# A change to a kernel

A Trainium2 kernel in raw Bass for eight cores. Each change is traced through the code before it is run; then its result is given, and at the end why.

## The inputs

From the reference program:

~~~python
D_MODEL = 1024
BATCH = 16
SEQ = 2048
DEPTH = 2
DEC_BATCH = 8
DEC_SEQ = 32
PAST_LEN = 2048
CHUNK = 64
W_ATTN = D_MODEL // 4
W_CONV = D_MODEL // 4
W_GMLP = D_MODEL // 4
W_POOL = D_MODEL // 4
MIX_WIDTH = W_ATTN + W_CONV + W_GMLP + W_POOL
HEAD_DIM = 64
N_Q_HEADS = W_ATTN // HEAD_DIM
N_KV_HEADS = 2
Q_PER_KV = N_Q_HEADS // N_KV_HEADS
KV_WIDTH = N_KV_HEADS * HEAD_DIM
WINDOW = 128
WINDOW_CHUNKS = WINDOW // CHUNK
ROPE_THETA = 500000.0
ROT_DIM = HEAD_DIM // 4
CONV_WIDTH = 3
GMLP_CHUNK = 128
GMLP_GROUPS = 4
GMLP_GROUP_DIM = W_GMLP // GMLP_GROUPS
POOL_WINDOWS = (2, 4, 8, 16)
POOL_GROUP_DIM = W_POOL // len(POOL_WINDOWS)
POOL_HIST = max(POOL_WINDOWS) - 1
D_FF = 2816
FFN_CONV_WIDTH = 3
NORM_EPS = 1e-6
PROJ_WIDTH = W_ATTN + 2 * KV_WIDTH + 3 * W_CONV + 2 * W_GMLP + W_POOL
kernel_name = 'hybrid_streaming_encoder_step'
def setup_inputs(seed: int = 0) -> dict:
    key = jax.random.key(seed)
    ks = jax.random.split(key, 24)
    f32 = jnp.float32
    def nrm(k, shape, s):
        return jax.random.normal(k, shape, f32) * s
    return {
        'x_prompt': nrm(ks[0], (BATCH, SEQ, D_MODEL), 1.0),
        'x_sample': nrm(ks[1], (DEC_BATCH, DEC_SEQ, D_MODEL), 1.0),
        'cache_attn_k': nrm(ks[2], (DEC_BATCH, DEPTH, WINDOW, N_KV_HEADS, HEAD_DIM), 1.0),
        'cache_attn_v': nrm(ks[3], (DEC_BATCH, DEPTH, WINDOW, N_KV_HEADS, HEAD_DIM), 1.0),
        'state_conv': nrm(ks[4], (DEC_BATCH, DEPTH, CONV_WIDTH - 1, W_CONV), 1.0),
        'state_pool': nrm(ks[5], (DEC_BATCH, DEPTH, POOL_HIST, W_POOL), 1.0),
        'state_ffn_conv': nrm(ks[6], (DEC_BATCH, DEPTH, FFN_CONV_WIDTH - 1, 2 * D_FF), 1.0),
        'g_mix': 1.0 + nrm(ks[7], (DEPTH, D_MODEL), 0.01),
        'w_in': nrm(ks[8], (DEPTH, D_MODEL, PROJ_WIDTH), D_MODEL ** -0.5),
        'attn_sink': nrm(ks[9], (DEPTH, N_Q_HEADS), 0.5),
        'conv_w': nrm(ks[10], (DEPTH, CONV_WIDTH, W_CONV), CONV_WIDTH ** -0.5),
        'gmlp_ln_g': 1.0 + nrm(ks[11], (DEPTH, W_GMLP), 0.01),
        'gmlp_ln_b': nrm(ks[12], (DEPTH, W_GMLP), 0.01),
        'gmlp_w': nrm(ks[13], (DEPTH, GMLP_GROUPS, GMLP_CHUNK, GMLP_CHUNK), GMLP_CHUNK ** -0.5),
        'gmlp_b': nrm(ks[14], (DEPTH, GMLP_GROUPS, GMLP_CHUNK), 0.01),
        'pool_w': nrm(ks[15], (DEPTH, len(POOL_WINDOWS), POOL_GROUP_DIM, POOL_GROUP_DIM), POOL_GROUP_DIM ** -0.5),
        'pool_scale': 1.0 + nrm(ks[16], (DEPTH, W_POOL), 0.01),
        'w_out': nrm(ks[17], (DEPTH, MIX_WIDTH, D_MODEL), MIX_WIDTH ** -0.5),
        'g_ffn': 1.0 + nrm(ks[18], (DEPTH, D_MODEL), 0.01),
        'w_up': nrm(ks[19], (DEPTH, D_MODEL, 2 * D_FF), D_MODEL ** -0.5),
        'ffn_conv_w': nrm(ks[20], (DEPTH, FFN_CONV_WIDTH, 2 * D_FF), FFN_CONV_WIDTH ** -0.5),
        'w_down': nrm(ks[21], (DEPTH, D_FF, D_MODEL), D_FF ** -0.5),
        'g_final': 1.0 + nrm(ks[22], (D_MODEL,), 0.01),
    }
~~~

## The kernel

This version passes the check below. Parts that the changes do not touch are left out, as marked.

~~~python
import numpy as np
from contextlib import ExitStack
import concourse.bass as bass
import concourse.mybir as mybir
from concourse.bass_utils import run_bass_kernel_spmd
F32 = mybir.dt.float32
BF16 = mybir.dt.bfloat16
AF = mybir.ActivationFunctionType
AX = mybir.AxisListType
ALU = mybir.AluOpType
NCORES = 8
D = 1024
SEQ = 2048
DEPTH = 2
# ... lines 15 to 17 left out
NJ = DFF // 128
HK = NJ // 2
# ... lines 20 to 22 left out
NUT = NJ
NDT = 16
NFT = NUT + NDT
# ... lines 26 to 35 left out
CHAIN = [(u, l) for g in range(4) for l in range(DEPTH) for u in (2 * g, 2 * g + 1)]
# ... lines 37 to 52 left out
def _prep_shared(inp):
# ... lines 54 to 70 left out
    wd = inp["w_down"].reshape(DEPTH, 2, HK, 128, 8, 128).transpose(0, 4, 1, 3, 2, 5)
    wd = np.ascontiguousarray(wd).reshape(DEPTH * NDT, 128, HK * 128)
# ... lines 73 to 123 left out
    def inc(self, *key):
        self.n += self.step
        assert key not in self.val, key
        self.val[key] = self.n
        return self.sem, self.step
# ... lines 129 to 143 left out
class Part:
    def __init__(self, i, x, m):
        u, l = CHAIN[i]
# ... lines 147 to 180 left out
def cast(i):
    return i in (0, 2)
class Engine:
# ... lines 184 to 190 left out
    first_tiles = m_load = f_load = f_store = m_store = io_load = end = piece
    def program(self):
        parts = self.c.parts
        self.setup()
        for s in range(NST + 2):
            mp = parts[s] if s < NST else []
            fp = parts[s - 1] if 1 <= s <= NST else []
            op = parts[s - 2] if s >= 2 and CHAIN[s - 2][1] == 1 else []
# ... lines 199 to 201 left out
            for d in range(NDT):
# ... lines 203 to 209 left out
    def slot_up(self, s, j, mp, fp, op):
# ... lines 211 to 218 left out
        if fp:
# ... lines 220 to 223 left out
            self.f_store(s, j)
# ... lines 225 to 303 left out
    def slot_down(self, s, d, mp, fp):
# ... lines 305 to 317 left out
        if fp:
            if d == 0 and len(fp) > 1:
                self.up(fp[1], NJ - 1)
            self.f_load(s, NUT + d + 3)
# ... lines 322 to 327 left out
        if fp:
# ... lines 329 to 334 left out
            self.f_store(s, NUT + d)
# ... lines 336 to 454 left out
class Places(Engine):
# ... lines 456 to 459 left out
    def io_load(self, s, j):
        c = self.c
        u = CHAIN[s][0]
# ... lines 463 to 487 left out
class TensorE(Engine):
# ... lines 489 to 701 left out
    def up(self, p, j):
        e, s, n = self.e, self.s, p.n
        e.wait_ge(*self.c.f_landed(p.i + 1, j))
        wt = self.c.f_tile(p.i + 1, j)
# ... lines 706 to 727 left out
    def down_first(self, p, d):
        self.down_part(p, d, 0, HK // 2)
    def down(self, p, d):
        if p.x:
            self.down_part(p, d, 0, HK // 2)
        self.down_part(p, d, HK // 2, HK).then_inc(*self.s.pe_ffn.inc("dn", *p.id, d))
    def down_part(self, p, d, k0, k1):
        e, s, n = self.e, self.s, p.n
        c, half = d // 2, d % 2
        e.wait_ge(*self.c.f_landed(p.i + 1, NUT + d))
        wt = self.c.f_tile(p.i + 1, NUT + d)
# ... lines 739 to 741 left out
        if c == 0:
            e.wait_ge(*s.pool_ffn.at("act", *p.id, half * HK + k1 - 1))
        for k in range(k0, k1):
            ins = e.matmul(b[:, 0:n], lhsT=wt[:, k * 128:(k + 1) * 128], rhs=p.act[:, half * HK + k, 0:n], start=half == 0 and k == 0, stop=half == 1 and k == HK - 1)
# ... lines 746 to 754 left out
class ScalarE(Engine):
# ... lines 756 to 833 left out
        before = self.c.conv_before(p, hf)
# ... lines 835 to 867 left out
        self.act(lnr[0:nt, 0:nb], lnr[0:nt, 0:nb], AF.Exp, scale=-0.5).then_inc(*s.act_mix.inc("lnr", *p.id))
    def pool_in(self, p, hf):
        e, s = self.e, self.s
        e.wait_ge(*s.pe_mix.at("P%d" % hf, *p.id))
        e.wait_ge(*s.dve_mix.at("ctail", hf, *p.id))
        if p.x:
            e.wait_ge(*s.dve_mix.at("pooled", hf, p.i, 0))
        self.act(self.m["pp"][:, hf, 15:15 + p.n], self.ps("P%d" % hf, *p.id)[:, 0:p.n], AF.Copy).then_inc(*s.act_mix.inc("P", hf, *p.id))
    def pool_out(self, p, hf):
        e, s = self.e, self.s
        e.wait_ge(*s.pe_mix.at("W", hf, *p.id))
        if hf == 0 and p.prev:
            e.wait_ge(*s.pe_mix.at("wo", *p.prev, 7))
        k = p.col(C_PSC, hf)
        self.act(p.mixT[:, 6 + hf, 0:p.n], self.ps("W", hf, *p.id)[:, 0:p.n], AF.Identity, scale=self.m["colt"][:, k:k + 1]).then_inc(*s.act_mix.inc("W", hf, *p.id))
    def exps(self, p, qb):
        e, s, nq, ne = self.e, self.s, 2 * p.qw, len(p.eos)
        wins = p.windows(qb)
        stat, ring = self.c.ring["ast"].buf(*p.id, qb), self.c.ring["Pn"]
        pn = ring.buf(*p.id, qb)
        e.wait_ge(*s.dve_mix.at("neg", *p.id, qb))
        for hh in range(2):
            key = p.id + (qb, hh)
            st = stat[:, hh]
            bv = self.ps("S", *key)[:].rearrange("p (e k) -> p e k", e=2)
            sc = C_IND + 2 * (p.l * 2 + hh) + (8 if p.sm else 0)
            self.act(st[0:nq, 0:ne, 0], st[0:nq, 0:ne, 1], AF.Exp, bias=self.m["colt"][0:nq, sc:sc + 1], scale=1.0).then_inc(*s.act_mix.inc("sink", *key))
            if ring.before(*p.id, qb):
                e.wait_ge(*s.pe_mix.at("T", *ring.before(*p.id, qb), hh))
            for eo in p.eos:
                w0, w1 = wins[eo]
                ins = self.act(pn[0:nq, eo, hh, w0:w1], bv[0:nq, eo, 0:w1 - w0], AF.Exp, bias=st[0:nq, eo, 1:2], scale=0.125, accum_out=st[0:nq, eo, 2:3])
            ins.then_inc(*s.act_mix.inc("S", *key))
    def turn(self, p, qb):
        e, s, nq = self.e, self.s, 2 * p.qw
        ring = self.c.ring["PT"]
        for hh in range(2):
            key = p.id + (qb, hh)
            pt = ring.buf(*key)
            e.wait_ge(*s.pe_mix.at("T", *key))
            if ring.before(*key):
                e.wait_ge(*s.pe_mix.at("O", *ring.before(*key)[:3]))
            bv = self.ps("T", *key)[:].rearrange("p (k e q) -> p k e q", k=2, e=2)
            if p.sm:
                self.act(pt[0:128, 0, 0, 0:nq], bv[0:128, 0, 0, 0:nq], AF.Copy)
                ins = self.act(pt[0:32, 1, 0, 0:nq], bv[0:32, 1, 0, 0:nq], AF.Copy)
            else:
                k0 = p.blocks(qb)[0]
                ins = self.act(pt[:, k0:2], bv[:, k0:2], AF.Copy)
            ins.then_inc(*s.act_mix.inc("T", *key))
    def history(self, p):
        if not p.last:
            self.e.wait_ge(*self.s.pe_mix.at("S", *p.id, 3, 1))
            self.act(p.kT[:, 0:128], p.kT[:, p.n:p.n + 128], AF.Copy).then_inc(*self.s.act_mix.inc("khist", *p.id))
    def up(self, p, j):
        e, s, m, n = self.e, self.s, self.m, p.n
        cc, ct = self.c.ring[p.cc], self.c.ring[p.ct1]
        c = cc.buf(*p.id, j)
        if cc.before(*p.id, j):
            e.wait_ge(*s.pool_ffn.at("act", *cc.before(*p.id, j)))
        for h in range(2):
            if h == 0:
                e.wait_ge(*s.pe_ffn.at("up", *p.id, j, 0 if j and not p.sm else 1))
            elif j and not p.sm:
                e.wait_ge(*s.pe_ffn.at("up", *p.id, j, 1))
            k = p.col(C_FCW) + (h * NJ + j) * 3 + 2
            self.act(c[:, h, 0:n], self.up_ps(p, j, h)[:, 0:n], AF.Identity, scale=m["colt"][:, k:k + 1]).then_inc(*s.act_ffn.inc("c", *p.id, j, h))
        if ct.before(*p.id, j):
            e.wait_ge(*s.pool_ffn.at("sum", *ct.before(*p.id, j)))
        k = p.col(C_FCW) + (NJ + j) * 3 + 1
        self.act(ct.buf(*p.id, j)[:, 0:n - 1], self.up_ps(p, j, 1)[:, 0:n - 1], AF.Identity, scale=m["colt"][:, k:k + 1]).then_inc(*s.act_ffn.inc("t1", *p.id, j))
        if j > 0:
            self.up_tail(p, j - 1)
    def up_tail(self, p, j):
        e, s, n = self.e, self.s, p.n
        c = self.c.ring[p.cc].buf(*p.id, j)
        if p.sm:
            e.wait_ge(*s.dve_ffn.at("hadd", *p.id, j))
        elif p.first:
            e.wait_ge(*s.dve_ffn.at("taps", *p.id, j, 0))
# ... lines 948 to 953 stand in the diff
        ss, r = f.buf(*p.id, tb)
        if f.before(*p.id, tb):
            e.wait_ge(*s.dve_fin.at("y", *f.before(*p.id, tb), 1))
        e.wait_ge(*s.pe_mix.at("P1", min(p.i + 1, NST - 1), 0))
        for half in range(2):
            e.wait_ge(*s.pe_fin.at(*p.id, tb, half))
            if self.c.y_before(p, tb):
                e.wait_ge(*s.act_fin.at("sq", *self.c.y_before(p, tb), half))
            b = self.ps("fin", *p.id, tb, half)
            self.act(self.c.parts[0][0].hnM[0:nt, 6 + half, :], b[0:nt, 0:512], AF.Square, scale=D ** -0.5, accum_out=ss[0:nt, half:half + 1]).then_inc(*s.act_fin.inc("sq", *p.id, tb, half))
class VectorE(Engine):
    def ps(self, *key):
        return self.m["ps"][self.c.bank[key]]
    def up_ps(self, p, j, h):
        b = self.ps("up", *p.id, j, h)
        return b[:, 256:512] if p.sm and h else b
    def setup(self):
        e, s, m = self.e, self.s, self.m
        e.memset(m["half"][:], -0.5).then_inc(*s.dve_mix.inc("half"))
        e.memset(m["ones"][:], 1.0).then_inc(*s.dve_mix.inc("ones"))
        for n in range(2):
            e.memset(m["Pn"][n][:], 0.0).then_inc(*s.dve_mix.inc("Pn0", n))
        e.wait_ge(*s.ld_const.at("ident"))
        e.tensor_copy(out=m["identb"][:], in_=m["ident"][:]).then_inc(*s.dve_mix.inc("identb"))
        e.wait_ge(*s.ld_const.at("colt"))
        sv = m["colt"][:, C_IND:C_IND + 16].rearrange("p (a b) -> p a b", b=2)
        e.tensor_scalar(out=sv[:, :, 1], in0=sv[:, :, 0], scalar1=-1.0, scalar2=None, op0=ALU.mult).then_inc(*s.dve_mix.inc("sinkneg"))
    def state_mix(self, p):
        e, s, m = self.e, self.s, self.m
        b = self.ps("stm", p.l)
        st = self.c.ring["io"].buf("stm%d" % p.l)
        e.wait_ge(*s.act_mix.at("stm", p.l))
        if p.prev:
            e.wait_ge(*s.pe_mix.at("O", *p.prev, 0))
        e.tensor_copy(out=m["sst"][:, 0:4], in_=b[:, 128:132])
        e.tensor_copy(out=m["sst"][:, 4:34], in_=b[:, 256:286])
        e.tensor_copy(out=m["vtms"][:, 0, :], in_=st[:, 128:256]).then_inc(*s.dve_mix.inc("stm", p.l))
    def state_ffn(self, p):
        e, s = self.e, self.s
        e.wait_ge(*s.pe_ffn.at("stf", p.l))
        if p.prev:
            e.wait_ge(*s.pe_state.at("f", *p.prev))
        e.tensor_copy(out=p.fh[:].rearrange("p t h j -> p (t h j)"), in_=self.ps("stf", p.l)[:, 0:88]).then_inc(*s.dve_ffn.inc("stf", p.l))
    def halo(self, p):
        if p.first:
            return
        e, s, m = self.e, self.s, self.m
        k = p.col(C_FCW)
        tap = m["colt"][:, k:k + 132].rearrange("p (h j t) -> p h j t", h=2, t=3)
        if p.prev:
            e.wait_ge(*s.pool_ffn.at("act", *p.prev, NJ - 1))
        if p.sm:
            e.wait_ge(*s.dve_ffn.at("stf", p.l))
        else:
            e.wait_ge(*s.dve_ffn.at("halo", *p.same, NJ - 1, 1))
        e.tensor_tensor(out=m["htmp"][:], in0=p.fh[:, 0], in1=tap[:, :, :, 0], op=ALU.mult).then_inc(*s.dve_ffn.inc("h0", *p.id))
        e.tensor_tensor(out=p.hcon[:, :, :, 0], in0=p.fh[:, 1], in1=tap[:, :, :, 1], op=ALU.mult).then_inc(*s.dve_ffn.inc("h1", *p.id))
        e.tensor_tensor(out=p.hcon[:, :, :, 1], in0=p.fh[:, 1], in1=tap[:, :, :, 0], op=ALU.mult).then_inc(*s.dve_ffn.inc("h2", *p.id))
        e.wait_ge(*s.dve_ffn.at("h1", *p.id))
        e.tensor_tensor(out=p.hcon[:, :, :, 0], in0=p.hcon[:, :, :, 0], in1=m["htmp"][:], op=ALU.add).then_inc(*s.dve_ffn.inc("hcon", *p.id))
    def norm_hn(self, p, kind, c):
        e, s, m, n = self.e, self.s, self.m, p.n
        hn = p.hnM if kind == "M" else p.hnF
        k = p.col(C_GMIX if kind == "M" else C_GFFN, c)
        if c == 0:
            e.wait_ge(*s.act_norm.at("rs", kind, *p.id))
            if kind == "M" and self.c.fin_in(p.i):
                e.wait_ge(*s.act_fin.at("sq", *self.c.fin_in(p.i), 1))
        e.scalar_tensor_tensor(out=hn[:, c, 0:n], in0=p.xT[:, c, 0:n], scalar=m["colt"][:, k:k + 1], in1=self.ps("norm", kind, *p.id)[:, 0:n], op0=ALU.mult, op1=ALU.mult).then_inc(*s.dve_norm.inc(kind, *p.id, c))
    def rope(self, p, name, dst, split):
        e, s, m, n = self.e, self.s, self.m, p.n
        b = self.ps(name, *p.id)
        a0, a1 = m["SC"][0], m["SC"][1]
        if self.c.rope_before(name, p):
            e.wait_ge(*s.dve_mix.at(*self.c.rope_before(name, p)))
        e.wait_ge(*s.pe_mix.at(name, *p.id))
        e.tensor_tensor(out=a0[:, 0:n], in0=b[:, 0:n], in1=p.ct[:, 0:n], op=ALU.mult).then_inc(*s.dve_mix.inc(name, "cos", *p.id))
        e.stream_shuffle(out=a1[:, 0:n], in_=b[:, 0:n], mask=SWAPM).then_inc(*s.dve_mix.inc(name, "shuf", *p.id))
        e.wait_ge(*s.dve_mix.at(name, "shuf", *p.id))
        e.tensor_tensor(out=a1[:, 0:n], in0=a1[:, 0:n], in1=p.st[:, 0:n], op=ALU.mult).then_inc(*s.dve_mix.inc(name, "sin", *p.id))
# ... lines 1034 to 1037 left out
        return e.tensor_tensor(out=dst, in0=a0, in1=a1, op=ALU.add)
    def proj_q(self, p, X):
# ... lines 1040 to 1050 left out
        dst = p.qab[:, 0, X * 32:X * 32 + 32] if p.sm else p.qab[:, 0:p.n // 64, X * 64:X * 64 + 64]
        self.rope(p, "Q%d" % X, dst, True).then_inc(*s.dve_mix.inc("Q%d" % X, "q", *p.id))
# ... lines 1053 to 1268 left out
class GpSimd(Engine):
# ... lines 1270 to 1304 left out
    def m_cast(self, i, k):
# ... lines 1306 to 1308 left out
        self.e.dma_start(out=c.m_tile(i, k)[:, :], in_=c.d["wm"][CHAIN[i][1] * NMT + k]).then_inc(*c.m_sig(i, k).inc("m", i, k))
    def m_load(self, i, k):
        if cast(i) and i:
            self.m_cast(i, k)
    def f_load(self, s, t):
        c = self.c
        s, t = (s + 1, t - NFT) if t >= NFT else (s, t)
        if s > NST or not cast(s - 1):
# ... lines 1317 to 1319 left out
        l = CHAIN[s - 1][1]
        src, n = (c.d["wu"][l * NUT + t], 2048) if t < NUT else (c.d["wd"][l * NDT + t - NUT], HK * 128)
        self.e.dma_start(out=c.f_tile(s, t)[:, 0:n], in_=src).then_inc(*c.f_sig(s, t).inc("f", s, t))
# ... lines 1323 to 1405 left out
    def up_tail(self, p, j):
        e, s, n = self.e, self.s, p.n
        c = self.c.ring[p.cc].buf(*p.id, j)
        if j == 0 and p.prev:
            e.wait_ge(*s.pe_ffn.at("dn", *p.prev, NDT - 1))
# ... lines 1411 to 1416 left out
class SyncE(Engine):
    STATE = {"k": "k", "v": "v", "c": "conv", "p": "pool", "f": "ffn"}
# ... lines 1419 to 1426 left out
        for half in range(2):
            self.io("xs%d" % half, c.d["x_s"][0][0:DEC_SEQ, half * 512:half * 512 + 512], DEC_SEQ, 512)
        self.io("stm0", c.d["st_m"][0], 128, 512)
    def io(self, key, src, rows, cols):
        e, c = self.e, self.c
        ring = c.ring["io"]
        k = key if isinstance(key, tuple) else (key,)
        if ring.before(*k):
            for w in c.io_used(*ring.before(*k)):
                e.wait_ge(*w)
        e.dma_start(out=ring.buf(*k)[0:rows, 0:cols], in_=src).then_inc(*self.s.ld_io[ring.slot(*k)].inc(*k))
    def tables(self, p):
        e, s, m, c = self.e, self.s, self.m, self.c
        if p.i == 0:
            e.wait_ge(*s.pe_mix.at("ld", 0, 0, 3, 1))
        else:
            e.wait_ge(*s.dve_mix.at("K", "sin", p.i - 1, 0))
        for z, t in enumerate((m["tabc"], m["tabs"])):
            e.dma_start(out=t[:, :], in_=c.d["tab_p"][z][:, p.t0:p.t0 + U]).then_inc(*s.ld_tab[z].inc(p.i))
        if p.i == 2:
            self.io("stm1", c.d["st_m"][1], 128, 512)
        if p.i == 0:
            e.wait_ge(*s.ld_const.at("colt"))
            for name, src in (("tsc", c.d["tab_s"][0]), ("tss", c.d["tab_s"][1])):
                if name == "tss":
                    e.wait_ge(*s.ld_const.at("tsc"))
                e.dma_start(out=m[name][:], in_=src).then_inc(*s.ld_const.inc(name))
    def proj_k(self, p):
        e, s, c = self.e, self.s, self.c
        if p.i == 0 and p.x == 0:
            e.wait_ge(*s.ld_const.at("tss"))
            e.dma_start(out=self.m["bct"][:], in_=c.d["bc"]).then_inc(*s.ld_const.inc("bct"))
            self.io("stf0", c.d["st_ffn"][0], 88, 128)
    def state_save(self, kind, p):
        e, s, d = self.e, self.s, self.c.d
        dst = d["o_s" + self.STATE[kind]][0][p.l] if p.sm else d["o_p" + self.STATE[kind]][p.b][p.l]
        rows = {"k": DEC_SEQ if p.sm else 128, "v": p.nt, "c": 4, "p": 30, "f": 88}[kind]
        ring = self.c.ring["stg"]
        e.wait_ge(*(s.dve_state if kind == "v" else s.act_state).at(kind, *p.id))
        e.dma_start(out=dst, in_=ring.buf(kind, *p.id)[0:rows, :]).then_inc(*s.st_stg[ring.slot(kind, *p.id)].inc(kind, *p.id))
    def value_ln(self, p, tb):
        if p.sm:
            self.e.wait_ge(*self.s.dve_mix.at("lnb", *p.id, tb))
            self.e.dma_start(out=self.c.d["o_sgv"][0][p.l], in_=self.m["gv"][0:p.nt, 0, :]).then_inc(*self.s.st_gv.inc(*p.id))
    def io_load(self, s, j):
        c = self.c
        u, _ = CHAIN[s]
        if s == 4 and j == 0:
            return self.io_x(u, j)
        return self.io_x(u, j)
    def io_x(self, u, j):
        c = self.c
        for k in c.io_pieces(j):
            tb, half = k // 2, k % 2
            r0 = u % 4 * U + tb * 128
            self.io(("x", u, k), c.d["x_p"][u // 4][r0:r0 + 128, half * 512:half * 512 + 512], 128, 512)
    def m_load(self, i, k):
        c = self.c
        if cast(i):
            return
        for w in c.m_free(i, k):
            self.e.wait_ge(*w)
        self.e.wait_ge(*c.m_stored(i, k))
        self.e.dma_start(out=c.m_tile(i, k)[:, :], in_=c.d["im_m"][CHAIN[i][1] * NMT + k]).then_inc(*c.m_sig(i, k).inc("m", i, k))
    def m_store(self, i, k):
        c = self.c
        if not cast(i):
            return
        self.e.wait_ge(*c.m_landed(i, k))
        self.e.dma_start(out=c.d["im_m"][CHAIN[i][1] * NMT + k], in_=c.m_tile(i, k)[:, :]).then_inc(*c.m_st(i, k).inc("m", i, k))
    def f_load(self, s, t):
        c = self.c
        s, t = (s + 1, t - NFT) if t >= NFT else (s, t)
        if s > NST or cast(s - 1):
            return
        for w in c.f_free(s, t):
            self.e.wait_ge(*w)
        self.e.wait_ge(*c.f_stored(s, t))
        l = CHAIN[s - 1][1]
        src, n = (c.d["im_u"][l * NUT + t], 2048) if t < NUT else (c.d["im_d"][l * NDT + t - NUT], HK * 128)
# ... lines 1507 to 1516 stand in the diff
        if p.i == 2:
            self.io("stf1", self.c.d["st_ffn"][1], 88, 128)
    def fin_y(self, p, tb):
        e, s, m, nt = self.e, self.s, self.m, p.nt
        dst = self.c.d["y_s"][0] if p.sm else self.c.d["y_p"][p.b]
        r0 = p.t0 + tb * 128
        for half in range(2):
            e.wait_ge(*s.dve_fin.at("y", *p.id, tb, half))
            e.dma_start(out=dst[r0:r0 + nt, half * 512:half * 512 + 512], in_=m["SC"][3 + half][0:nt, 0:512]).then_inc(*s.st_y[half].inc(*p.id, tb, half))
    def end(self):
        e, s = self.e, self.s
        for half in range(2):
            e.wait_ge(*s.st_y[half].at(NST - 1, 0, 3, half))
        for ring_sem in s.st_stg:
            e.wait_ge(ring_sem.sem, ring_sem.n)
        e.wait_ge(*s.st_gv.at(2, 1))
class Signals:
    pass
class Context:
    def __init__(self, m, d, s):
        self.m, self.d, self.s, self.bank = m, d, s, {}
        self.parts = [[Part(i, x, m) for x in range(final_x(i) + 1)] for i in range(NST)]
        self.ring = {"io": Ring(m["io"]), "sq": Ring(m["sq"]), "cc": Ring(m["cc"]), "ct": Ring(m["ct"]), "ccs": Ring(m["ccs"]), "cts": Ring(m["cts"]), "stg": Ring(m["stg"]),
                     "Pn": Ring(m["Pn"]), "On": Ring(m["On"]), "ast": Ring(m["ast"]), "PT": Ring(m["PT"]), "fin": Ring(m["fin"])}
        self.mring = [(0, k) for k in (0, 1, 2)] + [(i, k) for i in range(1, NST) for k in range(NMT)]
        self.fring = [("m", 0, k) for k in range(3, 7)] + [("f", s, t) for s in range(1, NST + 1) for t in range(NFT)]
        self.mat = {k: n for n, k in enumerate(self.mring)}
        self.fat = {k: n for n, k in enumerate(self.fring)}
    def part(self, i, x):
        return self.parts[i][x]
    def io_pieces(self, j):
        return range(0, 4) if j == 0 else range(2 * j + 2, min(2 * j + 4, 8))
    def stage(self, p, tb, half):
        if p.sm:
            return self.ring["io"].buf("xs%d" % half)
        if p.u == 0:
            return self.m["cc"][tb][:, half, :]
        return self.ring["io"].buf("x", p.u, 2 * tb + half)
    def io_sem(self, *key):
        return self.s.ld_io[self.ring["io"].slot(*key)].at(*key)
    def staged(self, p, tb, half):
        if p.sm:
            return self.io_sem("xs%d" % half)
        if p.u == 0:
            return self.s.ld_x0.at(tb, half)
        return self.io_sem("x", p.u, 2 * tb + half)
    def io_used(self, *key):
        s = self.s
        if key[0] == "x":
            return [s.pe_mix.at("ld", key[1], 0, key[2] // 2, key[2] % 2)]
        if key[0][:2] == "xs":
            return [s.pe_mix.at("ld", 0, 1, 0, int(key[0][2]))]
        if key[0][:3] == "stm":
            return [s.pe_mix.at("stm", int(key[0][3])), s.dve_mix.at("stm", int(key[0][3]))]
        return [s.pe_ffn.at("stf", int(key[0][3]))]
    def m_in_f(self, i, k):
        return i == 0 and 3 <= k < 7
    def m_in_act(self, i, k):
        return i == 0 and k >= 7
    def m_tile(self, i, k):
        if self.m_in_f(i, k):
            return self.m["wF"][k - 3]
        if self.m_in_act(i, k):
            return self.m["act"][0][:].rearrange("p j n -> p (j n)")[:, (k - 7) * 2048:(k - 6) * 2048]
        return self.m["wM"][self.mat[i, k] % 3]
    def m_sig(self, i, k):
        s = self.s
        if self.m_in_f(i, k):
            return s.fcast[k - 3]
        if self.m_in_act(i, k):
            return s.acast[k - 7]
        return (s.mcast if cast(i) else s.mload)[self.mat[i, k] % 3]
    def m_st(self, i, k):
        if self.m_in_f(i, k):
            return self.s.fstore[k - 3]
        return self.s.astore[k - 7] if self.m_in_act(i, k) else self.s.mstore[self.mat[i, k] % 3]
    def m_landed(self, i, k):
        return self.m_sig(i, k).at("m", i, k)
    def m_stored(self, i, k):
        i0 = 0 if CHAIN[i][1] == 0 else 2
        return self.m_st(i0, k).at("m", i0, k)
    def m_done(self, i, k):
        s, y = self.s, (i, final_x(i))
        if k in (5, 6):
            return s.pe_mix.at("V", *y, 0 if y[1] else 3)
        if k >= 8:
            return s.pe_mix.at("wo", *y, 2 * (k - 8) + 1)
        return s.pe_mix.at({0: "Q1", 1: "H0", 2: "B0", 3: "C1", 4: "U0", 7: "P1"}[k], *y)
    def m_free(self, i, k):
        if i == 0:
            return []
        before = self.mring[self.mat[i, k] - 3]
        return [self.m_done(*before)] + ([self.m_st(*before).at("m", *before)] if cast(before[0]) else [])
    def f_tile(self, s, t):
        return self.m["wF"][self.fat["f", s, t] % 4]
    def f_sig(self, s, t):
        return (self.s.fcast if cast(s - 1) else self.s.fload)[self.fat["f", s, t] % 4]
    def f_st(self, s, t):
        return self.s.fstore[self.fat["f", s, t] % 4]
    def f_landed(self, s, t):
        return self.f_sig(s, t).at("f", s, t)
    def f_stored(self, s, t):
        s0 = 1 if CHAIN[s - 1][1] == 0 else 3
        return self.f_st(s0, t).at("f", s0, t)
    def f_free(self, s, t):
        kind, i, k = self.fring[self.fat["f", s, t] - 4]
        if kind == "m":
            return [self.m_done(i, k), self.m_st(i, k).at("m", i, k)]
        y = (i - 1, final_x(i - 1))
        done = self.s.pe_ffn.at("up", *y, k, 1) if k < NUT else self.s.pe_ffn.at("dn", *y, k - NUT)
        return [done] + ([self.f_st(i, k).at("f", i, k)] if cast(i - 1) else [])
    def rope_before(self, name, p):
        order = [(n, q) for n in ("Q0", "Q1", "K") for q in self.parts[p.i]]
        at = order.index((name, p))
        if at == 0:
            return None
        n, q = order[at - 1]
        return (n, ("sum" if q.last else "k") if n == "K" else "q") + q.id
    def conv_before(self, p, hf):
        if p.x:
            return hf, (p.i, 0)
        if hf:
            return 0, (p.i, final_x(p.i))
        return (1, (p.i - 1, final_x(p.i - 1))) if p.i else None
    def fin_in(self, i):
        if i >= 2 and CHAIN[i - 2][1] == 1:
            y = (i - 2, final_x(i - 2))
            return y + (0 if y[1] else 3,)
        return None
    def y_before(self, p, tb):
        if tb:
            return p.id + (tb - 1,)
        if p.x:
            return (p.i, 0, 3)
        outs = [q[x] for q in self.parts for x in range(len(q)) if q[0].l == 1 and q[0].i < p.i]
        return outs[-1].id + (outs[-1].nb - 1,) if outs else None
    def vln(self, p, tb):
        return self.m["gv"][:, tb + 1 if p.sm else tb, :].bitcast(BF16)[:, 0:256]
    def gv_before(self, p):
        if p.x:
            return (p.i, 0)
        return (p.i - 1, final_x(p.i - 1)) if p.i else None
    def stg_before(self, kind, p):
        keys = [k for k in self.ring["stg"].keys if k[0] == kind]
        n = keys.index((kind,) + p.id)
        return keys[n - 1] if n else None
def emit(known):
    nc = bass.Bass("TRN2", target_bir_lowering=False)
    def din(name, shape):
        return nc.dram_tensor(name, list(shape), F32, kind="ExternalInput").ap()
    def dout(name, shape):
        return nc.dram_tensor(name, list(shape), F32, kind="ExternalOutput").ap()
    d = {}
    for name, key, shape in (("x_p", "x_p", (2, SEQ, D)), ("x_s", "x_s", (1, DEC_SEQ, D)), ("st_m", "st_m", (DEPTH, 128, 512)), ("st_ffn", "st_ffn", (DEPTH, 88, 128)),
                             ("wm", "wm", (DEPTH * NMT, 128, 2048)), ("wu", "wu", (DEPTH * NUT, 128, 2048)), ("wd", "wd", (DEPTH * NDT, 128, HK * 128)),
                             ("colt", "colt", (128, NCOLS)), ("bc", "bc", (128, 2048)), ("wmT", "wmT", (128, DEPTH * 4 * 128)), ("bsr", "bsr", (2, DEPTH * 2 * 128 + 128)),
                             ("wpb", "wpb", (128, DEPTH * 2 * 128)), ("ident", "ident", (128, 128)), ("tab_p", "tab_p", (2, 128, SEQ)), ("tab_s", "tab_s", (2, 128, DEC_SEQ))):
        d[key] = din(name, shape)
    for name, shape in (("im_m", [DEPTH * NMT, 128, 2048]), ("im_u", [DEPTH * NUT, 128, 2048]), ("im_d", [DEPTH * NDT, 128, HK * 128])):
        d[name] = nc.dram_tensor(name, shape, BF16, kind="Internal").ap()
    for name, shape in (("y_p", (2, SEQ, D)), ("y_s", (1, DEC_SEQ, D)), ("o_pk", (2, DEPTH, 128, 128)), ("o_pv", (2, DEPTH, 128, 128)), ("o_pconv", (2, DEPTH, 4, 128)),
                        ("o_ppool", (2, DEPTH, 30, 128)), ("o_pffn", (2, DEPTH, 88, 128)), ("o_sk", (1, DEPTH, DEC_SEQ, 128)), ("o_sv", (1, DEPTH, DEC_SEQ, 128)),
                        ("o_sconv", (1, DEPTH, 4, 128)), ("o_spool", (1, DEPTH, 30, 128)), ("o_sffn", (1, DEPTH, 88, 128)), ("o_sgv", (1, DEPTH, DEC_SEQ, 256))):
        d[name] = dout(name, shape)
    with ExitStack() as es:
        def sb(name, shape, dt=F32):
            return es.enter_context(nc.sbuf_tensor(name, list(shape), dt))
        def pair(name, shape, shape_s, dt=F32):
            return [sb(name, shape, dt), sb(name + "s", shape_s, dt)]
        def ring(name, n, shape, dt=F32):
            return [sb(f"{name}{i}", shape, dt) for i in range(n)]
        m = {
            "xT": ring("xT", 2, (128, 8, U)) + [sb("xTs", (128, 8, DEC_SEQ))],
            "hnM": pair("hnM", (128, 8, U), (128, 8, DEC_SEQ), BF16),
            "hnF": pair("hnF", (128, 8, U), (128, 8, DEC_SEQ), BF16),
            "mixT": pair("mixT", (128, 8, U), (128, 8, DEC_SEQ), BF16),
            "act": pair("act", (128, NJ, U), (128, NJ, DEC_SEQ), BF16),
            "qab": pair("qab", (128, U // 64, 128), (128, 1, 128), BF16),
            "ubuf": pair("ubuf", (128, 2, U), (128, 2, DEC_SEQ)),
            "hcon": pair("hcon", (128, 2, NJ, 2), (128, 2, NJ, 2)),
            "wM": ring("wsM", 3, (128, 2048), BF16),
            "wF": ring("wsF", 4, (128, 2048), BF16),
            "io": ring("io", 4, (128, 512)),
            "tabc": sb("tabc", (128, U)),
            "tabs": sb("tabs", (128, U)),
            "sq": ring("sq", 2, (128, U), BF16),
            "SC": ring("scr", 6, (128, 528)),
            "kT": ring("kT", DEPTH, (128, 128 + U), BF16),
            "vtm": ring("vtm", DEPTH, (128, 1 + U // 128, 128), BF16),
            "kTs": sb("kTs", (128, 128 + DEC_SEQ), BF16),
            "vtms": sb("vtms", (128, 2, 128), BF16),
            "On": ring("On", 2, (128, 2, 2, 64), BF16),
            "Pn": ring("Pn", 2, (128, 2, 2, 256), BF16),
            "PT": ring("PT", 2, (128, 2, 2, 128), BF16),
            "ast": ring("ast", 3, (128, 2, 2, 4)),
            "pp": sb("pp", (128, 2, 15 + U)),
            "phalo": ring("phalo", DEPTH, (128, 2, 2)),
            "gv": sb("gv", (128, 4, 256)),
            "st6": sb("st6", (128, 4, 6)),
            "mv": sb("mv", (128, 4, 2)),
            "lnr": sb("lnr", (128, 4)),
            "pinh": ring("pinh", DEPTH, (128, 2, 15)),
            "pooled": ring("pooled", 2, (128, U), BF16) + [ring("pooleds", 2, (128, DEC_SEQ), BF16)],
            "half": sb("minushalf", (128, 1)),
            "ptmp": sb("ptmp", (128, 16)),
            "fhalo": ring("fhalo", DEPTH, (128, 2, 2, NJ)),
            "sst": sb("sst", (128, 34)),
            "fhalos": sb("fhalos", (128, 2, 2, NJ)),
            "htmp": sb("htmp", (128, 2, NJ)),
            "cc": ring("cc", 4, (128, 2, U)),
            "ct": ring("ct1", 2, (128, U)),
            "ccs": ring("ccs", 3, (128, 2, DEC_SEQ)),
            "cts": ring("cts", 2, (128, DEC_SEQ)),
            "cstg": sb("cstg", (128, 2, 2)),
            "pstg": sb("pstg", (128, 15, 2)),
            "stg": ring("stg", 2, (128, 128)),
            "fin": [(sb(f"fss{i}", (128, 4)), sb(f"finr{i}", (128, 2))) for i in range(2)],
            "colt": sb("coltS", (128, NCOLS)),
            "bct": sb("bcS", (128, 2048)),
            "ident": sb("identS", (128, 128)),
            "ones": sb("ones_bf", (128, 128), BF16),
            "identb": sb("ident_bf", (128, 128), BF16),
            "wmT": sb("wmTS", (128, DEPTH * 4 * 128), BF16),
            "bsr": sb("bsrS", (2, DEPTH * 2 * 128 + 128), BF16),
            "wpb": sb("wpbS", (128, DEPTH * 2 * 128), BF16),
            "tsc": sb("tsc", (128, DEC_SEQ)),
            "tss": sb("tss", (128, DEC_SEQ)),
            "ps": [es.enter_context(nc.psum_tensor(f"psb{i}", [128, 512], F32)) for i in range(8)],
        }
        table = []
        def signal(name, step=1):
            s = Signal(es.enter_context(nc.semaphore(name)), step, None if known is None else known[len(table)])
            table.append(s)
            return s
        def many(name, n):
            return [signal(f"{name}{i}", 16) for i in range(n)]
        s = Signals()
        s.pe_mix, s.pe_ffn, s.pe_norm, s.pe_fin, s.pe_state = (signal(n) for n in ("pemix", "peffn", "penorm", "pefin", "pestate"))
        s.act_mix, s.act_ffn, s.act_norm, s.act_fin, s.act_state = (signal(n) for n in ("actmix", "actffn", "actnorm", "actfin", "actstate"))
        s.dve_mix, s.dve_ffn, s.dve_norm, s.dve_fin, s.dve_state, s.dve_x = (signal(n) for n in ("dvemix", "dveffn", "dvenorm", "dvefin", "dvestate", "dvex"))
        s.pool_mix, s.pool_ffn, s.pool_norm, s.pool_fin = (signal(n) for n in ("poolmix", "poolffn", "poolnorm", "poolfin"))
        s.mcast, s.mload, s.mstore = many("mcast", 3), many("mload", 3), many("mstore", 3)
        s.fcast, s.fload, s.fstore = many("fcast", 4), many("fload", 4), many("fstore", 4)
        s.acast, s.astore = many("acast", 5), many("astore", 5)
        s.ld_io, s.ld_tab, s.st_y, s.st_stg = many("ldio", 4), many("ldtab", 2), many("sty", 2), many("ststg", 2)
        s.st_gv = signal("stgv", 16)
        s.ld_const, s.ld_cast, s.ld_x0 = Each(signal, "ldconst"), Each(signal, "ldcast"), Each(signal, "ldx")
        c = Context(m, d, s)
        Places(None, c).program()
        with nc.Block() as block:
            block.tensor(lambda e: TensorE(e, c).program())
            block.scalar(lambda e: ScalarE(e, c).program())
            block.vector(lambda e: VectorE(e, c).program())
            block.gpsimd(lambda e: GpSimd(e, c).program())
            block.sync(lambda e: SyncE(e, c).program())
    return nc, [t.val for t in table]
class Each:
    def __init__(self, signal, name):
        names = {"ldconst": ["ident", "colt", "tsc", "tss", "bct"], "ldcast": ["wmT", "bsr", "wpb"], "ldx": [(tb, half) for tb in range(4) for half in range(2)]}[name]
        self.of = {k: signal(f"{name}{n}", 16) for n, k in enumerate(names)}
    def inc(self, *key):
        return self.of[key if len(key) > 1 else key[0]].inc(*key)
    def at(self, *key):
        return self.of[key if len(key) > 1 else key[0]].at(*key)
def build_program():
    _, known = emit(None)
    return emit(known)[0]
_CACHE = {}
def kernel(**inp):
    inp = {k: np.asarray(v) for k, v in inp.items()}
    shared = _prep_shared(inp)
    if "nc" not in _CACHE:
        _CACHE["nc"] = build_program()
    nc = _CACHE["nc"]
    in_maps = []
    for i in range(NCORES):
        m = dict(shared)
        m["x_p"] = np.ascontiguousarray(inp["x_prompt"][2 * i:2 * i + 2])
        m["x_s"] = np.ascontiguousarray(inp["x_sample"][i:i + 1])
        st_m = np.zeros((DEPTH, 128, 512), np.float32)
        st_m[:, :, 0:128] = inp["cache_attn_k"][i].reshape(DEPTH, 128, 128)
        st_m[:, :, 128:256] = inp["cache_attn_v"][i].reshape(DEPTH, 128, 128)
        st_m[:, 0:4, 256:384] = inp["state_conv"][i].reshape(DEPTH, 4, 128)
        st_m[:, 0:30, 384:512] = inp["state_pool"][i].reshape(DEPTH, 30, 128)
        m["st_m"] = st_m
        m["st_ffn"] = np.ascontiguousarray(inp["state_ffn_conv"][i].reshape(DEPTH, 88, 128))
        in_maps.append(m)
    res = run_bass_kernel_spmd(nc, in_maps, core_ids=list(range(NCORES)))
    R = res.results
    def cat(name):
        return np.concatenate([np.asarray(r[name]) for r in R], axis=0)
    B, DB = 16, 8
    y_prompt = cat("y_p")
    y_sample = cat("y_s")
    pk = cat("o_pk").reshape(B, DEPTH, 128, 2, 64)
    pv = cat("o_pv").reshape(B, DEPTH, 128, 2, 64)
    pconv = cat("o_pconv").reshape(B, DEPTH, 2, 256)
    ppool = cat("o_ppool").reshape(B, DEPTH, 15, 256)
    pffn = cat("o_pffn").reshape(B, DEPTH, 2, 2 * DFF)
    sk = cat("o_sk").reshape(DB, DEPTH, DEC_SEQ, 2, 64)
    sv = cat("o_sv").reshape(DB, DEPTH, DEC_SEQ, 2, 64)
    sconv = cat("o_sconv").reshape(DB, DEPTH, 2, 256)
    spool = cat("o_spool").reshape(DB, DEPTH, 15, 256)
    sffn = cat("o_sffn").reshape(DB, DEPTH, 2, 2 * DFF)
    sgv = cat("o_sgv").reshape(DB, DEPTH, DEC_SEQ, 256)
    outs = (y_prompt, y_sample, pk, pv, pconv, ppool, pffn, sk, sv, sconv, spool, sffn, sgv)
    return tuple(np.ascontiguousarray(o, dtype=np.float32) for o in outs)
~~~

## The check

Each version is built for the chip and then run in the instruction-level simulator with its race detector on. The run must end, and the outputs must be finite and agree with the reference within bounds. A version can fail by a data race, a semaphore race, a deadlock, NaN or inf, wrong values, a read of memory that it has not written, or a refusal by the build. The simulator fills memory that was never written with NaN and refuses most reads of bytes that still belong to an earlier tile.

## Change 1, to the kernel above

~~~diff
--- before.py
+++ after.py
@@ -948,6 +948,12 @@
         else:
             e.wait_ge(*s.pool_ffn.at("halo", *p.id, j))
         self.act(c[:, 0, 0:n], c[:, 0, 0:n], AF.Silu).then_inc(*s.act_ffn.inc("silu", *p.id, j))
+    def f_store(self, s, t):
+        c = self.c
+        if not cast(s - 1) or t >= NUT:
+            return
+        self.e.wait_ge(*c.f_landed(s, t))
+        self.e.dma_start(out=c.d["im_u"][CHAIN[s - 1][1] * NUT + t], in_=c.f_tile(s, t)[:, 0:2048]).then_inc(*c.f_st(s, t).inc("f", s, t))
     def fin_sq(self, p, tb):
         e, s, m, nt = self.e, self.s, self.m, p.nt
         f = self.c.ring["fin"]
@@ -1507,10 +1513,10 @@
         self.e.dma_start(out=c.f_tile(s, t)[:, 0:n], in_=src).then_inc(*c.f_sig(s, t).inc("f", s, t))
     def f_store(self, s, t):
         c = self.c
-        if not cast(s - 1):
+        if not cast(s - 1) or t < NUT:
             return
         l = CHAIN[s - 1][1]
-        dst, n = (c.d["im_u"][l * NUT + t], 2048) if t < NUT else (c.d["im_d"][l * NDT + t - NUT], HK * 128)
+        dst, n = c.d["im_d"][l * NDT + t - NUT], HK * 128
         self.e.wait_ge(*c.f_landed(s, t))
         self.e.dma_start(out=dst, in_=c.f_tile(s, t)[:, 0:n]).then_inc(*c.f_st(s, t).inc("f", s, t))
     def history(self, p):
~~~

### Trace

1. Hunk 1 adds `ScalarE.f_store`: for `cast(s - 1)` and `t < NUT` it waits `f_landed(s, t)`, then issues a DMA of the 2048 bf16 columns of `f_tile(s, t)` to `im_u`, with the increment `c.f_st(s, t).inc("f", s, t)` on `fstore[...]`. Hunk 2 makes `SyncE.f_store` return for `t < NUT`, so it keeps only the `im_d` stores, on the same `fstore` semaphores. No shape, buffer or bank changes.

2. Legality of the new DMA. It is SBUF to DRAM, bf16 to bf16, issued from ScalarE. The Trainium skill, "DMA: Bandwidth & Descriptors", allows plain copies from SP or ACT and binds only casts to GpSimd. The source bytes are waited for through `f_landed`. This operand closes.

3. Which slots are shared? `fring` starts with ("m",0,3..6), then ("f",s,t). `NJ` is 2816/128 = 22, so `NUT` = 22 and `NFT` = 38. `fat["f",s,t]` = 4 + 38(s-1) + t. For s=1 the slot is t%4; for s=3 it is (80+t)%4 = t%4. `cast` holds for i in (0, 2), hence s=1 and s=3. Each `fstore[q]` now gets increments from ScalarE (t=0..21) and from SyncE (m tiles 3..6 and t=22..37).

4. Question: how does a wait learn its value? `inc` runs `self.n += self.step` and `self.val[key] = self.n`, so a key's number is its place in emission order, not in run time. `emit` registers tensor, scalar, vector, gpsimd, sync, and the first pass supplies `known` from `t.val`. While a single engine incremented `fstore`, emission order and queue order were the same. That no longer holds.

5. Numbers for scalar before sync. Slot 0: t = 0,4,8,12,16,20 for s=1 gives 16..96, and again for s=3 gives 112..192. Then `SyncE.m_store(0, 3)` gets key ("m",0,3) = 208. Slot 1: t=1..21 step 4, twice, is 12 increments, so ("m",0,4) = 208. Slots 2 and 3 have 5 tiles per pass, 10 in all, 160, so ("m",0,5) and ("m",0,6) = 176.

6. First consumers. `f_free(1, 0)` looks at fring[0] = ("m",0,3) and returns `self.m_st(i, k).at("m", i, k)`, that is `fstore[0] >= 208`. The wait lines of `GpSimd.f_load` (1317 to 1319) are left out, so this consumer is not relied on alone. `SyncE.m_load(1, 3)` is printed: `self.e.wait_ge(*c.m_stored(i, k))` with i0 = 0 gives `fstore[0] >= 208` too.

7. Can `fstore[0]` reach 208 before `m_load(1, 3)`? It needs 13 completed stores. Available: one m store (16) and at most six s=1 ScalarE stores (96), giving 112. SyncE's own later stores sit behind its blocked wait. The six s=3 stores wait for `f_landed(3, t)` in ScalarE's step s=3, which follows ScalarE's work on the mix of i=1. That mix needs tile (1,3) for `C1` on TensorE, which is exactly the blocked load. The cycle closes: SyncE waits for a count that needs s=3, and s=3 needs the load.

8. A middle trip confirms it. `f_free(2, 0)` takes fring[38] = ("f",1,34), slot 2. SyncE's values there: m 176, t=22,26,30,34 give 192,208,224,240. At that moment at most 1 + 5 + 4 stores have run, 160. That wait, printed in `SyncE.f_load`, cannot be met either.

9. Does the outcome depend on the block's emission order? If sync were emitted first, ("m",0,3) would be 16, but ("f",1,0) would come after all of SyncE's slot 0 increments: m, then t=24,28,32,36 twice, 9 in all, so 160. `f_stored(2, 0)` then needs `fstore[0] >= 160`. The stores possible without s=3 are 1 + 6 + 4 = 11, or 176, so this one could be met; `f_stored(2, 20)` needs 240, which cannot be. The hang remains.

10. A race is also present in kind. `f_stored(2, 0)` is `fstore[0] >= 16` in the printed order, which the m store alone can meet before ScalarE's store of (1,0) lands, and two queues increment one semaphore. In the printed order, though, SyncE first has to get past waits of 208 and 240, so a low wait of this kind is not reached ahead of the block.

11. The last pass, t=37, is slot 1 and adds nothing different. Weighing: the stall at the inflated `fstore` values is certain on every schedule; the racing low waits lie behind it. The forecast is that the engines stop waiting on one another early, around the load of the second part's mix weights or the first FFN tiles, a deadlock.

Verdict before the run: it deadlocks (chance of passing: 3 in 100).

### Result

The version deadlocked.

~~~text
DeadlockException: Deadlock detected!
simulate(): machine quiescent with 5 timeline(s) still parked — deadlock:
  Core 0: ACT waits for PE, PE waits for PL, PL waits for ACT.
  Core 0: ACT is stuck at I-20803 (EventSemaphore, just before kernel.py:757): pemix (Sem100) is 68 and must be >= 71. PE I-622 (Matmult, kernel.py:620) would add 1, but comes 4 instructions after I-618, where PE is stuck; 941 more instructions would add to it.
  Core 0: PE is stuck at I-618 (EventSemaphore, just before kernel.py:620): poolmix (Sem116) is 12 and must be >= 14. PL I-34974 (TensorTensor, kernel.py:1287) would add 1, but comes 4 instructions after I-34970, where PL is stuck; 263 more instructions would add to it.
  Core 0: PL is stuck at I-34970 (EventSemaphore, just before kernel.py:1328): fstore0 (Sem137) is 16 and must be >= 208. ACT I-20883 (DMACopy, kernel.py:956) would add 16, but comes 80 instructions after I-20803, where ACT is stuck; 19 more instructions would add to it.
  Core 0: SP is stuck at I-39518 (EventSemaphore, just before kernel.py:1476): dvemix (Sem110) is 106 and must be >= 123. DVE I-27547 (TensorTensor, kernel.py:1145) would add 1, but comes 2 instructions after I-27545, where DVE is stuck; 1168 more instructions would add to it.
  Core 0: DVE is stuck at I-27545 (EventSemaphore, just before kernel.py:1145): pemix (Sem100) is 68 and must be >= 69. PE I-622 (Matmult, kernel.py:620) would add 1, but comes 4 instructions after I-618, where PE is stuck; 941 more instructions would add to it.
~~~

## Trying a fix

Steps 4 to 6 found it: PL (line 1328) waits for `fstore0` at 208 with 16 there; that is key ("m",0,3), numbered after ScalarE's twelve increments. Each issuing engine needs its own semaphores, so `f_st` must separate up tiles from SyncE's down and m tiles.

~~~diff
--- before.py
+++ after.py
@@ -1619,5 +1619,5 @@
         return (self.s.fcast if cast(s - 1) else self.s.fload)[self.fat["f", s, t] % 4]
     def f_st(self, s, t):
-        return self.s.fstore[self.fat["f", s, t] % 4]
+        return (self.s.ustore if t < NUT else self.s.fstore)[self.fat["f", s, t] % 4]
     def f_landed(self, s, t):
         return self.f_sig(s, t).at("f", s, t)
@@ -1763,5 +1763,5 @@
         s.pool_mix, s.pool_ffn, s.pool_norm, s.pool_fin = (signal(n) for n in ("poolmix", "poolffn", "poolnorm", "poolfin"))
         s.mcast, s.mload, s.mstore = many("mcast", 3), many("mload", 3), many("mstore", 3)
-        s.fcast, s.fload, s.fstore = many("fcast", 4), many("fload", 4), many("fstore", 4)
+        s.fcast, s.fload, s.fstore, s.ustore = many("fcast", 4), many("fload", 4), many("fstore", 4), many("ustore", 4)
         s.acast, s.astore = many("acast", 5), many("astore", 5)
         s.ld_io, s.ld_tab, s.st_y, s.st_stg = many("ldio", 4), many("ldtab", 2), many("sty", 2), many("ststg", 2)
~~~

Key ("m",0,3) becomes 16 again, and `ustore` is numbered only in ScalarE's order. Stores of one slot stay chained, since the next cast load waits for the previous store through `f_free`, so uncounted increments are ordered. Four more semaphores are needed, which should fit. The remaining risk is a new cycle through ScalarE's wait in `f_store`, whose neighbours in `slot_up` are left out; loads run three tiles ahead, so it looks small. Chance of passing: 90 in 100.

The patched version passed the check.

The run confirms the forecast: the deadlock is gone, and no race or second fault showed (the patched version was not run on a chip). The patch cures the fault and keeps all of the change, at the cost of four semaphores. The forecast's "loads run three tiles ahead" is printed for `slot_down` only; for `slot_up` it is a guess at left-out lines. The chaining through `f_free` rests on the left-out lines 1317 to 1319 of `GpSimd.f_load`; the parked wait of PL shows it for tile (1, 0) only. "Each issuing engine needs its own semaphores" is too strict: if the stores of a slot are chained in tile order, one semaphore would also do, with its keys numbered in that order (not run).

## Why change 1 failed

A wait number is fixed by emission order: `self.n += self.step` and `self.val[key] = self.n`. This rule comes from the code. Before the change SyncE alone incremented `fstore`, so emission order was issue order, and each slot's number matched the stores that had to be complete.

A chip would hang too: the unreachable count is in the program, and the Trainium skill ("Debugging Trainium Hangs") names unsatisfiable semaphore waits as a cause of hangs (not run).

The trace in hindsight. The forecast of the trace was right. Steps 4 and 5 decided it: the emission-order rule and the inflated value of `("m", 0, 3)`. The message's total also fits: 12 ScalarE and 8 SyncE increments remain, which is I-20883 plus 19.

Step 7 is false in "The cycle closes: SyncE waits for a count": SP is parked on `dvemix`, 106 against 123, and the cycle is ACT, PE, PL. The `fstore0` wait that is met first is PL's. Its claim about SyncE's "later stores" also rested on the left-out order of calls.

Step 6 named PL's wait but set it aside for the left-out lines; the result settles that it exists. Step 2 is false in "binds only casts to GpSimd": the page it cites also binds DMAs that accumulate to GpSimd. This does not touch the plain copy here. In step 9, "this one could be met" overlooks `f_free(1, 4)`: with sync emitted first it would ask 160 for the store of tile (1, 0), and hang earlier. The race of step 10 was not reached in the failing run; the patched version lacks it, since `f_stored(2, 0)` is now `ustore[0] >= 16`, the m store no longer adds to that semaphore, and its first increment is the store of (1, 0).

To carry over. When a change moves some increments of a semaphore to another engine, and wait values are counted in emission order, recompute the value of each key that is waited for, and compare it with the increments that can have completed by that wait. A value that is too high can hang; one that is too low can let the wait pass before its own store has landed.
